# A change to a kernel

A Trainium2 kernel in raw Bass. Each change is traced through the code before it is run; then its result is given, and at the end why.

## The inputs

From the reference program:

~~~python
D_MODEL = 1024
BATCH = 1
SEQ = 256
DEPTH = 2
ROPE_THETA = 10000.0
MLA_HEADS = 8
MLA_NOPE_DIM = 64
MLA_ROPE_DIM = 32
MLA_V_DIM = 64
MLA_Q_RANK = 768
MLA_KV_RANK = 256
Q_BLOCK = 128
NSA_HEADS = 8
NSA_GROUPS = 2
NSA_HEADS_PER_GROUP = NSA_HEADS // NSA_GROUPS
NSA_HEAD_DIM = 64
CMP_BLOCK = 32
CMP_STRIDE = 16
CMP_HIDDEN = 2 * NSA_HEAD_DIM
SEL_BLOCK = 64
SEL_TOPN = 16
WINDOW = 512
NSA_Q_CHUNK = 64
FORCE_SCORE = 1e9
PEER_HEADS = 8
PEER_KEY_DIM = 128
PEER_N_KEYS = 128
PEER_N_EXPERTS = PEER_N_KEYS * PEER_N_KEYS
PEER_TOPK = 16
PEER_TOKEN_CHUNK = 128
DEEPNORM_ALPHA = (2 * DEPTH) ** 0.25
DEEPNORM_BETA = (8 * DEPTH) ** -0.25
LN_EPS = 1e-5
RMS_EPS = 1e-6
NEG_BIG = -1e30
MLA_MIX = MLA_HEADS * MLA_V_DIM
NSA_MIX = NSA_HEADS * NSA_HEAD_DIM
IN_WIDTHS = (MLA_Q_RANK, MLA_KV_RANK, MLA_ROPE_DIM, NSA_MIX,
             6 * NSA_GROUPS * NSA_HEAD_DIM, 3 * NSA_HEADS, 2 * D_MODEL)
IN_WIDTH = sum(IN_WIDTHS)
kernel_name = "hybrid_mla_nsa_peer_deepnorm"
~~~

The reference program's inputs, by name, type and shape:

~~~text
x: float32 [1, 256, 1024]
positions: int32 [1, 256]
ln_in_g: float32 [1024]
ln_in_b: float32 [1024]
w_in: float32 [2, 1024, 4408]
mla_q_norm: float32 [2, 768]
mla_w_uq: float32 [2, 768, 768]
mla_kv_norm: float32 [2, 256]
mla_w_ukv: float32 [2, 256, 1024]
nsa_cmp_k_pe: float32 [2, 32, 64]
nsa_cmp_k_w1: float32 [2, 2048, 128]
nsa_cmp_k_w2: float32 [2, 128, 64]
nsa_cmp_v_pe: float32 [2, 32, 64]
nsa_cmp_v_w1: float32 [2, 2048, 128]
nsa_cmp_v_w2: float32 [2, 128, 64]
w_branch_mla: float32 [2, 512, 1024]
w_branch_nsa: float32 [2, 512, 1024]
w_out: float32 [2, 1024, 1024]
ln1_g: float32 [2, 1024]
ln1_b: float32 [2, 1024]
peer_w_query: float32 [2, 1024, 1024]
peer_sub_keys: float32 [2, 8, 2, 128, 64]
peer_u: float32 [2, 16384, 1024]
peer_v: float32 [2, 16384, 1024]
ln2_g: float32 [2, 1024]
ln2_b: float32 [2, 1024]
~~~

## The kernel

This version passes the check below. Parts that the changes do not touch are left out, as marked.

~~~python
from contextlib import ExitStack
import numpy as np
import concourse.bass as bass
from concourse import mybir
F32 = mybir.dt.float32
F32R = mybir.dt.float32r
I32 = mybir.dt.int32
U32 = mybir.dt.uint32
BF16 = mybir.dt.bfloat16
ALU = mybir.AluOpType
ACT = mybir.ActivationFunctionType
AX = mybir.AxisListType
P = 128
SEQ, D, DEPTH = 256, 1024, 2
TT = SEQ // P
DK = D // P
HEADS = 8
NOPE, ROPE, VDIM = 64, 32, 64
QKD = NOPE + ROPE
Q_RANK, KV_RANK = 768, 256
HD = 64
GROUPS = 2
CMP_BLOCK, CMP_STRIDE = 32, 16
NCMP = (SEQ - CMP_BLOCK) // CMP_STRIDE + 1
NKEYS, TOPK = 128, 16
ALPHA = (2 * DEPTH) ** 0.25
LN_EPS, RMS_EPS, NEG = 1e-5, 1e-6, -1e30
MLA_SCALE, NSA_SCALE = QKD ** -0.5, HD ** -0.5
LOWEST = -3.0e38
TWO_PI = 2 * np.pi
PI_A = 6.28125
PI_B = np.round((TWO_PI - PI_A) * 2.0 ** 20) / 2.0 ** 20
PI_C = float(np.float32(TWO_PI - PI_A - PI_B))
ROUND = 12582912.0
C_KR = Q_RANK + KV_RANK
C_NQ = C_KR + ROPE
C_KV = C_NQ + HEADS * HD
C_NG = C_KV + 6 * GROUPS * HD
C_MG = C_NG + 3 * HEADS
GW = GROUPS * HD
COLS_A = [(C_NQ, 512), (C_KV, GW), (C_KV + 2 * GW, GW), (C_KV + 4 * GW, GW), (C_KV + 5 * GW, GW)]
ROT = HEADS + 3 * GROUPS
COLS_B = [(C_KV + GW, GW), (C_KV + 3 * GW, GW), (C_KR, ROPE), (C_NG, 3 * HEADS)]
WB = 2 * GW + ROPE + 3 * HEADS
SLOTS = 4
N_LAT, N_UQ, N_UKV, N_B, N_A, N_MG, N_BR, N_OUT, N_PQ = 8, 6, 2, 4, 8, 16, 8, 8, 8
MG_EARLY = 2
T_LAT = 0
T_UQ = T_LAT + N_LAT
T_B = T_UQ + N_UQ
T_UKV = T_B + N_B
T_MG = T_UKV + N_UKV
T_A = T_MG + MG_EARLY
T_MG2 = T_A + N_A
T_BR = T_MG2 + N_MG - MG_EARLY
MG_TILE = [T_MG + c for c in range(MG_EARLY)] + [T_MG2 + c for c in range(N_MG - MG_EARLY)]
T_OUT = T_BR + N_BR
T_PQ = T_OUT + N_OUT
FRONT = T_PQ + N_PQ
T_U = FRONT
T_V = T_U + NKEYS
NT = T_V + NKEYS
TURNS = NT // SLOTS
AHEAD = 3
assert NT % SLOTS == 0 and FRONT % SLOTS == 0
A_LAT, A_RMS, A_B, A_HID, A_KCVC, A_CS, A_ATT, A_BR, A_PQ, A_SCR, A_U, A_G = (
    0, 8, 10, 17, 19, 20, 24, 40, 48, 56, 64, 192)
ATT_ORDER = "F0 F1 O0 F2 O1 F3 O2 F4 F5 O3 F6 F7 O4 O5 O6 O7".split()
O_USE = [A_ATT + ATT_ORDER.index(f"O{k}") for k in range(8)]
MG_USE = [12, 13, 14, 15, 16, 18, 22, 23] + [A_ATT + ATT_ORDER.index(f"F{k}") for k in range(8)]
NACC = 256
R_RMS, R_HID, R_KCVC, R_CS, R_O, R_SCR, R_G = 0, 2, 3, 4, 6, 14, 22
NREADY = R_G + SEQ // 4
NG = SEQ // 4
HOTS = 4
X_XT, X_Q, X_K, X_NQ, X_KT, X_CD, X_PC, X_AT, X_XT2, X_PK = 0, 4, 8, 12, 16, 18, 20, 24, 42, 46
NTR = 48
W_UQ, W_UKV, W_A, W_OUT, W_V = range(5)
NWIDE = 5
R_LAT, R_LN1, R_LN2 = TT, TT + 1, 2 * TT + 1
OPEN = 1
UNITS = [("mla", 0), ("mla", 1), ("sel", 0), ("win", 0), ("sel", 1), ("win", 1)]
NU = len(UNITS) * TT
O_OF = [0, 1, 2, 2, 3, 3]
def unit(u):
    tt, i = divmod(u, len(UNITS))
    kind, hg = UNITS[i]
    tr = [X_AT + u] if tt == 0 else [X_AT + 6 + 2 * (u - 6), X_AT + 7 + 2 * (u - 6)]
    return kind, hg, tt, tt * 4 + O_OF[i], tr
class Steps:
    def __init__(self, eng, sem, base, per_pass, apart=None):
        self.eng, self.sem, self.base, self.per_pass, self.n = eng, sem, base, per_pass, 0
        self.apart = apart
    def link(self, ins):
        ins.then_inc(self.sem, 1)
        self.n += 1
        self.eng.wait_ge(self.sem, self.base + self.n)
        if self.apart is not None:
            self.eng.sem_inc(self.apart, 1)
    def mark(self, ins):
        ins.then_inc(self.sem, 1)
        self.n += 1
    def settle(self):
        self.eng.wait_ge(self.sem, self.base + self.n)
        if self.apart is not None:
            self.eng.sem_inc(self.apart, 1)
    def end(self):
        assert self.n == self.per_pass, (self.n, self.per_pass)
def build(nc, t, out):
    with ExitStack() as ctx:
        def sem(name):
            return ctx.enter_context(nc.semaphore(name))
        base = 16512
        def at(name, shape, dt, offset):
            return nc.alloc_sbuf_tensor_at(name, shape, dt, offset=base + offset)
        K = 1024
        big = at("big", [P, NKEYS, SEQ], F32, 0)
# ... lines 118 to 140 left out
        w1 = at("w1", [P, 2, 16, P], F32, 0)
        gates = at("gates", [P, 16, SEQ], F32, 88 * K)
        sq = at("sq", [P, 8, SEQ], F32, 104 * K)
        sc = at("sc", [P, 2, 4, SEQ], F32, 104 * K)
        pT = at("pT", [P, 2, 2, 512], F32, 112 * K)
        pcT = at("pcT", [16, HEADS, SEQ], F32, 120 * K)
        S0 = NKEYS - 16
        o = 128 * K
        xs = at("xs", [P, TT, D], F32, o)
        xT_hi = at("xT_hi", [P, DK, SEQ], F32R, o + 8 * K)
        xT_lo = at("xT_lo", [P, DK, SEQ], F32R, o + 16 * K)
        hot_i = at("hot_i", [P, HOTS, 4, P], F32, o + 8 * K)
        hot_j = at("hot_j", [P, HOTS, 4, P], F32, o + 16 * K)
        w_hi = at("w_hi", [P, SLOTS, SEQ], F32R, o + 16 * K)
        w_lo = at("w_lo", [P, SLOTS, SEQ], F32R, o + 20 * K)
        raw = at("raw", [P, SLOTS, 1024], F32, o + 24 * K)
        lo = at("lo", [P, SLOTS, 1024], F32R, o + 24 * K)
        hi = at("hi", [P, SLOTS, 1024], F32R, o + 40 * K)
        o += 56 * K
        where = [o]
        def small(name, shape, dt=F32):
            size = int(np.prod(shape[1:])) * (2 if dt == BF16 else 4)
            got = at(name, shape, dt, where[0])
            where[0] += (size + 31) // 32 * 32
            assert base + where[0] <= 229344
            return got
# ... lines 167 to 184 left out
        picksT = small("picksT", [P, 3, SEQ])
# ... lines 186 to 211 left out
        w2 = small("w2", [P, 2, HD])
        hid = small("hid", [P, 2, GROUPS * NCMP])
        kc = small("kc", [HD, GROUPS * NCMP])
        vc = small("vc", [16, GROUPS, HD])
        pos_i = small("pos_i", [P, TT], I32)
        pos_f = small("pos_f", [P, TT])
        freq = small("freq", [P, 48])
        ang = at("ang", [P, 4, TT, 48], F32, 0)
        warm = small("warm", [P, 2])
        acc = ctx.enter_context(nc.psum_tensor("acc", [P, 2, 512], F32))
        tr = ctx.enter_context(nc.psum_tensor("tr", [P, 2, 512], F32))
        wide = ctx.enter_context(nc.psum_tensor("wide", [P, TT, 1024], F32))
        loaded = [sem(f"loaded{s}") for s in range(SLOTS)]
        hi_done = sem("hi_done")
        lo_done = sem("lo_done")
        slot_free = [sem(f"slot_free{s}") for s in range(SLOTS)]
        acc_ready = sem("acc_ready")
        acc_read = [sem("acc_read0"), sem("acc_read1")]
        tr_ready = sem("tr_ready")
# ... lines 231 to 273 left out
        hot_i_odd = sem("hot_i_odd")
        hot_j_ready = sem("hot_j_ready")
        w_hi_done = sem("w_hi_done")
        w_lo_done = sem("w_lo_done")
        dve_step = sem("dve_step")
        route_step = sem("route_step")
        ln_step = sem("ln_step")
        pool_step = sem("pool_step")
        warm_step = sem("warm_step")
        stored = sem("stored")
        apart = sem("apart")
        block = ctx.enter_context(nc.Block())
        @block.sync
        def _(sp):
            for free in slot_free:
                sp.sem_inc(free, OPEN)
            sp.dma_start(pos_i[:], t["positions"]).then_inc(pos_loaded, 16)
            sp.dma_start(freq[:], t["freq"].partition_broadcast(P)).then_inc(pos_loaded, 16)
            for tt in range(TT):
                sp.dma_start(xs[:, tt], t["x"][:, tt]).then_inc(x_loaded[tt], 16)
            def load(l, src, first, turns):
                with sp.Fori(0, turns) as q:
                    for s in range(SLOTS):
                        turn = l * TURNS + (q + first // SLOTS)
                        sp.wait_ge(slot_free[s], OPEN + turn)
                        sp.dma_start(raw[:, s], src[l, q * SLOTS + s]).then_inc(loaded[s], 16)
            with sp.Fori(0, DEPTH) as l:
# ... lines 301 to 307 left out
        def _(pool):
            pst = Steps(pool, pool_step, 0, 10)
            def ln_load(i):
                for r in range(2):
                    pool.dma_start(ln_par[:, r], t["ln"][i, r].partition_broadcast(P)).then_inc(ln_loaded, 16)
# ... lines 313 to 327 left out
            def rsqrt(n, a, b):
                pool.wait_ge(var_ready, n + 1)
                nc.gpsimd.tensor_tensor(rstd[:, a:b], var[:, a:b], neg_half[:, a:b], ALU.pow).then_inc(rstd_ready, 1)
            for tt in range(TT):
                rsqrt(tt, tt, tt + 1)
            with pool.Fori(0, DEPTH) as l:
                pool.wait_ge(slot_free[SLOTS - 1], OPEN + l * TURNS)
                pool.dma_start(lat_g[:], t["lat_g"][l]).then_inc(small_loaded, 16)
                pool.dma_start(pe[:], t["cmp_pe"][l]).then_inc(small_loaded, 16)
                pool.dma_start(w2[:], t["cmp_w2"][l]).then_inc(small_loaded, 16)
                rsqrt(5 * l + R_LAT, 0, 2 * TT)
                pool.wait_ge(slot_free[(T_MG - 1) % SLOTS], OPEN + l * TURNS + (T_MG - 1) // SLOTS + 1)
                pool.dma_start(w1[:], t["cmp_w1"][l]).then_inc(w1_loaded, 16)
                pool.wait_ge(tr_ready, l * NTR + X_NQ)
# ... lines 342 to 353 left out
        def _(act):
            def split_hi(l, q, s):
                act.wait_ge(loaded[s], (l * TURNS + q + 1) * 16)
                nc.scalar.activation(hi[:, s], raw[:, s], ACT.Identity).then_inc(hi_done, 1)
            def tile_step(l, n):
                split_hi(l, (n + AHEAD) // SLOTS, (n + AHEAD) % SLOTS)
            def tile_used(l, q, s):
                act.wait_ge(slot_free[s], OPEN + l * TURNS + q + 1)
            def tr_copy(l, i, dst, src):
                act.wait_ge(tr_ready, l * NTR + i + 1)
                nc.scalar.activation(dst, src, ACT.Identity).then_inc(tr_read[i % 2], 1)
            def warm_up(func, n):
                nc.scalar.activation(warm[:, 1:2], warm[:, 0:1], func).then_inc(warm_step, 1)
                act.wait_ge(warm_step, n)
            act.wait_ge(consts_ready, 1)
            nc.scalar.activation(ident_r[:], ident[:], ACT.Identity).then_inc(masks_ready, 1)
# ... lines 370 to 373 left out
            with act.Fori(0, DEPTH) as l:
# ... lines 375 to 377 left out
                def transposed_hi(first, hi_first, dst):
                    for g in range(4):
                        act.wait_ge(tr_ready, l * NTR + first + g + 1)
                        nc.scalar.activation(dst(g), tr[:, (first + g) % 2].rearrange("p (c t) -> p c t", c=4),
                                             ACT.Identity).then_inc(tr_hi, 1)
                def xT_part(g):
                    tt, cg = divmod(g, 2)
                    return xT_hi[:, 4 * cg:4 * cg + 4, tt * P:(tt + 1) * P]
# ... lines 386 to 402 left out
                def gate_copy(c, split=True):
                    n, use = MG_TILE[c], MG_USE[c]
                    tile_used(l, n // SLOTS, n % SLOTS)
                    nc.scalar.activation(gates[:, c], acc[:, use % 2, :SEQ], ACT.Identity).then_inc(acc_read[use % 2], 1)
                    if split:
                        tile_step(l, n)
# ... lines 409 to 414 left out
                def heads_copy(i, part, width, bank, scale=1.0):
                    act.wait_ge(tr_ready, l * NTR + i + 1)
                    nc.scalar.activation(part, tr[:width, bank].rearrange("p (h t) -> p h t", h=4), ACT.Identity,
                                         scale=scale).then_inc(tr_read[bank], 1)
# ... lines 419 to 427 left out
                gate_copy(4)
                act.wait_ge(acc_ready, l * NREADY + R_HID + 1)
                nc.scalar.activation(hid[:], acc[:, A_HID % 2, :2 * GROUPS * NCMP].rearrange("p (c n) -> p c n", c=2),
                                     ACT.Gelu).then_inc(acc_read[A_HID % 2], 1)
                gate_copy(5)
                for tt in range(TT):
                    act.wait_ge(cmp_shifted, l * TT + tt + 1)
                    nc.scalar.activation(cs[:, tt, :, :NCMP], cs[:, tt, :, :NCMP], ACT.Exp).then_inc(cmp_exp, 1)
                gate_copy(6)
# ... lines 437 to 441 left out
                def copy_o(oi):
                    act.wait_ge(acc_ready, l * NREADY + R_O + oi + 1)
                    tt, i = divmod(oi, 4)
                    bank = O_USE[oi] % 2
                    nc.scalar.activation(oT_hi[:, i // 2, 2 * (i % 2):2 * (i % 2) + 2, tt * P:(tt + 1) * P],
                                         acc[:, bank, :256].rearrange("p (c t) -> p c t", c=2), ACT.Identity).then_inc(o_hi, 1)
                def copy_pT(u):
                    for kb, i in enumerate(unit(u)[4]):
                        if i % 2 == 0:
                            tr_copy(l, i, pT[:, u % 2, kb], tr[:, 0])
                def exp_scores(u):
                    tt = unit(u)[2]
                    if u >= 2:
                        act.wait_ge(tr_ready, l * NTR + unit(u - 2)[4][-1] + 1)
                    act.wait_ge(max_ready, l * NU + u + 1)
                    for h in range(4):
                        ins = nc.scalar.activation(sc[:, u % 2, h, :(tt + 1) * P],
                                                   wide[:, u % 2, 256 * h:256 * h + (tt + 1) * P],
                                                   ACT.Exp, bias=negmax[:, u % 2, h:h + 1],
                                                   accum_out=sums[:, u % 2, h:h + 1])
                    ins.then_inc(exp_ready, 1)
# ... lines 463 to 474 left out
                for b in range(2):
                    act.wait_ge(acc_read[b], OPEN + l * (NACC // 2) + A_BR // 2)
                g2 = gates[:].rearrange("p (b c) t -> p b c t", b=2)
                for q in range(4):
                    nc.scalar.activation(g2[:, :, 2 * q:2 * q + 2], g2[:, :, 2 * q:2 * q + 2],
                                         ACT.Sigmoid).then_inc(gates_ready, 1)
                for q in range(4):
                    for e in range(2):
                        tile_step(l, T_BR + 2 * q + e)
                    act.wait_ge(mix_sum, l * 4 + q + 1)
                    nc.scalar.activation(xT_hi[:, 2 * q:2 * q + 2], mix[:, q % 2, 0].rearrange("p (f t) -> p f t", f=2),
                                         ACT.Identity).then_inc(mix_hi, 1)
                for n in range(T_OUT, T_PQ):
                    tile_step(l, n)
                transposed_hi(X_XT2, 4, xT_part)
                warm_up(ACT.Gelu, l * 2 + 2)
                with act.Fori(0, N_PQ // SLOTS) as i:
                    for e in range(SLOTS):
                        tile_used(l, (i + (T_PQ + e) // SLOTS), (T_PQ + e) % SLOTS)
                        nc.scalar.activation(pqT[:, i * SLOTS + e], acc[:, e % 2, :SEQ],
                                             ACT.Identity).then_inc(acc_read[e % 2], 1)
                        split_hi(l, (i + (T_PQ + e + AHEAD) // SLOTS), (T_PQ + e + AHEAD) % SLOTS)
                for i in range(8):
                    c, p = divmod(i, 2)
                    act.wait_ge(acc_ready, l * NREADY + R_SCR + i + 1)
                    nc.scalar.activation(big[:, S0 + 4 * c:S0 + 4 * c + 4, p * P:(p + 1) * P],
                                         acc[:, p].rearrange("p (u n) -> p u n", u=4),
                                         ACT.Identity).then_inc(acc_read[p], 1)
                def gelu_tile(i, e):
                    n = T_U + e
                    tile_used(l, (i * 2 + n // SLOTS), n % SLOTS)
                    nc.scalar.activation(big[:, i * 8 + e], acc[:, e % 2, :SEQ], ACT.Gelu).then_inc(acc_read[e % 2], 1)
                def after_gelu(i, e):
                    n = T_U + e + AHEAD
                    split_hi(l, (i * 2 + n // SLOTS), n % SLOTS)
                with act.Fori(0, NKEYS // 8 - 1) as i:
                    for e in range(8):
                        gelu_tile(i, e)
                        after_gelu(i, e)
                for e in range(8):
                    gelu_tile(NKEYS // 8 - 1, e)
                    if e < 7:
                        after_gelu(NKEYS // 8 - 1, e)
                act.wait_ge(best_ready, l + 1)
                nc.scalar.activation(picks[:, 2], picks[:, 2], ACT.Exp).then_inc(gate_exp, 1)
                after_gelu(NKEYS // 8 - 1, 7)
                def distances(i, e):
                    act.wait_ge(acc_ready, l * NREADY + (R_G + 1 - HOTS) + (i * HOTS + e))
                    for r in range(4):
                        tok = i * (4 * HOTS) + (4 * e + r)
                        ins = nc.scalar.activation(hot_i[:, e % HOTS, r], iota[:], ACT.Abs,
                                                   bias=picksT[:, 0, bass.ds(tok, 1)], scale=-1.0)
                    ins.then_inc(distance_done, 1)
                def one_hot(i, e):
                    if e % 2 == 1:
                        return
                    act.wait_ge(distance_done, l * NG + (i * HOTS + (e + 1)))
                    nc.scalar.activation(hot_i[:, e], hot_i[:, e], ACT.Relu, bias=ones[:, 0:1],
                                         scale=-1.0).then_inc(hot_i_ready, 1)
                act.wait_ge(tr_read[X_PK % 2], OPEN + l * (NTR // 2) + NTR // 2)
                distances(0, 0)
                with act.Fori(0, NG // HOTS - 1) as i:
# ... lines 537 to 543 left out
                def split_w_hi(j, s):
                    nc.scalar.activation(w_hi[:, s], big[:, j], ACT.Identity).then_inc(w_hi_done, 1)
                for b in range(2):
                    act.wait_ge(acc_read[b], OPEN + l * (NACC // 2) + NACC // 2)
                for j in range(AHEAD):
                    split_w_hi(j, j)
# ... lines 550 to 557 left out
        def _(dve):
            def split_lo(l, q, s):
                dve.wait_ge(hi_done, l * NT + q * SLOTS + s + 1)
                nc.vector.tensor_tensor(lo[:, s], raw[:, s], hi[:, s].bitcast(F32), ALU.subtract).then_inc(lo_done, 1)
            def tile_step(l, n):
                split_lo(l, (n + AHEAD) // SLOTS, (n + AHEAD) % SLOTS)
            def tile_used(l, q, s):
                dve.wait_ge(slot_free[s], OPEN + l * TURNS + q + 1)
            def tr_copy(l, i, dst, src):
                dve.wait_ge(tr_ready, l * NTR + i + 1)
                nc.vector.tensor_copy(dst, src).then_inc(tr_read[i % 2], 1)
            def statistics(tt, chain):
                for c in range(2):
                    chain.link(nc.vector.bn_stats(stats[:, tt, c], xs[:, tt, 512 * c:512 * c + 512]))
                dve.sem_inc(apart, 1)
                chain.link(nc.vector.bn_aggr(mv[:, tt], stats[:, tt].rearrange("p c s -> p (c s)")))
            def normalise(tt, nth, loads, chain, meanwhile=None):
                nc.vector.tensor_scalar(var[:, tt:tt + 1], mv[:, tt, 1:2], LN_EPS, None, ALU.add).then_inc(var_ready, 1)
                dve.wait_ge(ln_loaded, loads)
                chain.link(nc.vector.scalar_tensor_tensor(out=xs[:, tt], in0=xs[:, tt], scalar=mv[:, tt, 0:1],
                                                          in1=ln_par[:, 0], op0=ALU.subtract, op1=ALU.mult))
                if meanwhile is not None:
                    meanwhile()
                dve.wait_ge(rstd_ready, nth + 1)
                nc.vector.scalar_tensor_tensor(out=xs[:, tt], in0=xs[:, tt], scalar=rstd[:, tt:tt + 1],
                                               in1=ln_par[:, 1], op0=ALU.mult, op1=ALU.add).then_inc(x_ready, 1)
            dve.sem_inc(mixed_ready, OPEN)
            tab = Steps(dve, tables_step, 0, 19)
# ... lines 586 to 597 left out
            tab.link(nc.vector.scalar_tensor_tensor(out=ang[:, 1], in0=ang[:, 0], scalar=-1.0, in1=ang[:, 0],
                                                    op0=ALU.mult, op1=ALU.max))
            nc.vector.tensor_scalar(ang[:, 1], ang[:, 1], -1.0, float(np.pi / 2), ALU.mult, ALU.add).then_inc(angles_ready, 1)
            chain = Steps(dve, ln_step, 0, TT * 4)
            for tt in range(TT):
# ... lines 603 to 621 left out
            with dve.Fori(0, DEPTH) as l:
                st = Steps(dve, dve_step, l * DVE_STEPS, DVE_STEPS)
                split_lo(l, 0, 0)
                def transposed_lo(first, hi_first, dst_hi, dst_lo):
                    for g in range(4):
                        dve.wait_ge(tr_hi, l * 8 + hi_first + g + 1)
                        nc.vector.tensor_tensor(dst_lo(g), tr[:, (first + g) % 2].rearrange("p (c t) -> p c t", c=4),
                                                dst_hi(g).bitcast(F32), ALU.subtract).then_inc(tr_read[(first + g) % 2], 1)
                def x_part(part):
                    def f(g):
                        tt, cg = divmod(g, 2)
                        return part[:, 4 * cg:4 * cg + 4, tt * P:(tt + 1) * P]
                    return f
                def rotate(dst, src, cos, sin, heads, width, tmp_a, tmp_b, release=None):
                    h = width // 2
                    a = tmp_a[:, :heads * width].rearrange("p (h d) -> p h d", d=width)
                    b = tmp_b[:, :heads * width].rearrange("p (h d) -> p h d", d=width)
                    full = [P, heads, width]
                    half = [P, heads, h]
                    st.link(nc.vector.tensor_tensor(a, src, cos.unsqueeze(1).broadcast_to(full), ALU.mult))
                    st.link(nc.vector.tensor_tensor(b[:, :, :h], src[:, :, h:], sin[:, :h].unsqueeze(1).broadcast_to(half), ALU.mult))
                    st.link(nc.vector.tensor_tensor(b[:, :, h:], src[:, :, :h], sin[:, h:].unsqueeze(1).broadcast_to(half), ALU.mult))
                    if release is not None:
                        release()
                    return nc.vector.tensor_tensor(dst, a, b, ALU.add)
# ... lines 647 to 707 left out
                    def release():
                        nc.vector.tensor_copy(v_win[:, tt], wide[:, tt, ROT * HD:]).then_inc(wide_read[tt], 1)
# ... lines 710 to 769 left out
                def largest(u):
                    keys_n = (unit(u)[2] + 1) * P
                    dve.wait_ge(wide_ready, l * NU + u + 1)
                    nc.vector.tensor_reduce(negmax[:, u % 2], wide[:, u % 2].rearrange("p (h k) -> p h k", h=4)[:, :, :keys_n],
                                            AX.X, ALU.max, negate=True).then_inc(max_ready, 1)
                def weights_out(u):
                    kind, hg, tt, oi, trs = unit(u)
                    dve.wait_ge(exp_ready, l * NU + u + 1)
                    st.link(nc.vector.reciprocal(recip[:, u % 2], sums[:, u % 2]))
                    if kind != "mla":
                        g = ngate[:, tt].rearrange("p (h b) -> p h b", b=3)[:, 4 * hg:4 * hg + 4, 1 if kind == "sel" else 2]
                        st.link(nc.vector.tensor_tensor(recip[:, u % 2], recip[:, u % 2], g, ALU.mult))
                    for h in range(4):
                        s = sc[:, u % 2, h, :(tt + 1) * P]
                        ins = nc.vector.tensor_scalar(s, s, recip[:, u % 2, h:h + 1], None, ALU.mult)
                    ins.then_inc(p_ready, 1)
                def copy_pT(u):
                    for kb, i in enumerate(unit(u)[4]):
                        if i % 2 == 1:
                            tr_copy(l, i, pT[:, u % 2, kb], tr[:, 1])
                def output_lo(oi):
                    tt, i = divmod(oi, 4)
                    bank = O_USE[oi] % 2
                    dve.wait_ge(o_hi, l * 8 + oi + 1)
                    part = (slice(None), i // 2, slice(2 * (i % 2), 2 * (i % 2) + 2), slice(tt * P, (tt + 1) * P))
                    nc.vector.tensor_tensor(oT_lo[part], acc[:, bank, :256].rearrange("p (c t) -> p c t", c=2),
                                            oT_hi[part].bitcast(F32), ALU.subtract).then_inc(acc_read[bank], 1)
# ... lines 797 to 809 left out
                def mixed_lo(q):
                    dve.wait_ge(mix_hi, l * 4 + q + 1)
                    nc.vector.tensor_tensor(xT_lo[:, 2 * q:2 * q + 2], mix[:, q % 2, 0].rearrange("p (f t) -> p f t", f=2),
                                            xT_hi[:, 2 * q:2 * q + 2].bitcast(F32), ALU.subtract).then_inc(mixed_ready, 1)
                for q in range(4):
                    for e in range(2):
# ... lines 816 to 826 left out
                    for e in range(2):
                        dve.wait_ge(acc_read[e], OPEN + l * (NACC // 2) + A_BR // 2 + q + 1)
                    nc.vector.tensor_tensor(mix[:, q % 2, 0], mix[:, q % 2, 0], mix[:, q % 2, 1], ALU.add).then_inc(mix_sum, 1)
                tile_step(l, T_OUT)
                mixed_lo(3)
                for n in range(T_OUT + 1, T_PQ - AHEAD):
                    tile_step(l, n)
                def add_and_norm(nth, last_tile, use, request, loads, meanwhile=None):
                    for tt in range(TT):
                        if tt == 0:
                            dve.wait_ge(half_ready, l * 2 + nth + 1)
                        else:
                            tile_used(l, last_tile // SLOTS, last_tile % SLOTS)
                        nc.vector.scalar_tensor_tensor(out=xs[:, tt], in0=xs[:, tt], scalar=ALPHA, in1=wide[:, tt],
                                                       op0=ALU.mult, op1=ALU.add).then_inc(wide_read[tt], 1)
                        dve.wait_ge(wide_read[tt], OPEN + l * NWIDE + use + 1)
                        statistics(tt, st)
                        normalise(tt, 5 * l + request + tt, loads, st, meanwhile if tt == TT - 1 else None)
# ... lines 845 to 851 left out
                for b in range(2):
                    dve.wait_ge(acc_read[b], OPEN + l * (NACC // 2) + A_U // 2)
                dve.sem_inc(apart, 1)
                def route(i, splits):
                    rt = Steps(dve, route_step, (l * 16 + i) * ROUTE_STEPS, ROUTE_STEPS, apart)
                    kk = [P, TOPK, TOPK]
                    k2 = [P, 2, TOPK, TOPK]
                    unit_places = picks[:, 0:2].rearrange("p a t (h k) -> p a (t h) k", k=TOPK)[:, :, i]
                    unit_gates = picks[:, 2].rearrange("p t (h k) -> p (t h) k", k=TOPK)[:, i]
                    stages = [
                        [lambda: nc.vector.tensor_copy(r_s[:].rearrange("p a n -> p (a n)"), big[:, i + S0])],
                        [lambda p=p: nc.vector.max(r_v[:, p, 0:8], r_s[:, p]) for p in range(2)],
                        [lambda p=p: nc.vector.match_replace(r_s2[:, p], r_v[:, p, 0:8], r_s[:, p], LOWEST) for p in range(2)]
                        + [lambda p=p: nc.vector.max_index(r_i[:, p, 0:8], r_v[:, p, 0:8], r_s[:, p]) for p in range(2)],
                        [lambda p=p: nc.vector.max(r_v[:, p, 8:16], r_s2[:, p]) for p in range(2)],
                        [lambda: nc.vector.tensor_tensor(
                            r_c[:].rearrange("p (a b) -> p a b", a=TOPK), r_v[:, 0].unsqueeze(2).broadcast_to(kk),
                            r_v[:, 1].unsqueeze(1).broadcast_to(kk), ALU.add)]
                        + [lambda p=p: nc.vector.max_index(r_i[:, p, 8:16], r_v[:, p, 8:16], r_s2[:, p]) for p in range(2)],
                        [lambda: nc.vector.max(r_best[:, 0:8], r_c[:]), lambda: nc.vector.tensor_copy(r_if[:], r_i[:])],
                        [lambda: nc.vector.match_replace(r_c2[:], r_best[:, 0:8], r_c[:], LOWEST),
                         lambda: nc.vector.max_index(r_pos[:, 0:8], r_best[:, 0:8], r_c[:])],
                        [lambda: nc.vector.max(r_best[:, 8:16], r_c2[:])],
                        [lambda: nc.vector.max_index(r_pos[:, 8:16], r_best[:, 8:16], r_c2[:]),
                         lambda: nc.vector.tensor_scalar(unit_gates, r_best[:], r_best[:, 0:1], None, ALU.subtract)],
                        [lambda: nc.vector.tensor_scalar(r_ab[:, 0], r_pos[:], 4, None, ALU.logical_shift_right),
                         lambda: nc.vector.tensor_scalar(r_ab[:, 1], r_pos[:], 15, None, ALU.bitwise_and)],
                        [lambda: nc.vector.tensor_copy(r_abf[:], r_ab[:])],
                        [lambda: nc.vector.tensor_tensor(
                            r_eq[:], r_abf[:].unsqueeze(3).broadcast_to(k2),
                            iota[:, :TOPK].unsqueeze(1).unsqueeze(1).broadcast_to(k2), ALU.is_equal)],
                        [lambda: nc.vector.tensor_tensor(
                            r_eq[:], r_eq[:], r_if[:].unsqueeze(2).broadcast_to(k2), ALU.mult)],
                        [lambda: nc.vector.tensor_reduce(unit_places, r_eq[:], AX.X, ALU.add)],
                    ]
                    assert sum(map(len, stages)) == ROUTE_STEPS
                    split_after = [round((len(stages) - 1) * (e + 0.5) / 8) for e in range(8)]
                    for g, stage in enumerate(stages):
                        for ins in stage:
                            rt.mark(ins())
                        for e in range(splits):
                            if split_after[e] == g:
                                after_route(i, e)
                        rt.settle()
                    rt.end()
                def after_route(i, e):
                    n = T_U + e + AHEAD
                    split_lo(l, (i * 2 + n // SLOTS), n % SLOTS)
                with dve.Fori(0, NKEYS // 8 - 1) as i:
                    route(i, 8)
                route(NKEYS // 8 - 1, 8 - AHEAD)
                nc.vector.tensor_copy(gsum[:, 0:1], gsum[:, 0:1]).then_inc(best_ready, 1)
                nc.vector.tensor_copy(places_b[:], picks[:, 1]).then_inc(whole_ready, 1)
                tr_copy(l, X_PK, picksT[:, 0:2], tr[:, X_PK % 2].rearrange("p (k t) -> p k t", k=2))
                after_route(NKEYS // 8 - 1, 5)
                dve.wait_ge(gate_exp, l + 1)
                g = picks[:, 2].rearrange("p t (h k) -> p (t h) k", k=TOPK)
                st.link(nc.vector.tensor_reduce(gsum[:], g, AX.X, ALU.add))
                st.link(nc.vector.reciprocal(gsum[:], gsum[:]))
                nc.vector.tensor_tensor(g, g, gsum[:].unsqueeze(2).broadcast_to([P, TT * HEADS, TOPK]),
                                        ALU.mult).then_inc(picks_ready, 1)
                after_route(NKEYS // 8 - 1, 6)
                tr_copy(l, X_PK + 1, picksT[:, 2], tr[:, (X_PK + 1) % 2, :SEQ])
                for b in range(2):
                    dve.wait_ge(tr_read[b], OPEN + l * (NTR // 2) + NTR // 2)
                dve.sem_inc(apart, 1)
                def gated_rows(i, e):
                    dve.wait_ge(acc_ready, l * NREADY + (R_G + 1 - HOTS) + (i * HOTS + e))
                    dve.wait_ge(apart_j_ready, l * NG + (i * HOTS + (e + 1)))
                    nc.vector.scalar_tensor_tensor(
                        out=hot_j[:, e % HOTS], in0=wide[:, e % HOTS // 2, 512 * (e % 2):512 * (e % 2) + 512].rearrange("p (t j) -> p t j", t=4),
                        scalar=0.0, in1=picksT[:, 2, bass.ds(i * (4 * HOTS) + 4 * e, 4)].unsqueeze(2).broadcast_to([P, 4, P]),
                        op0=ALU.is_equal, op1=ALU.mult).then_inc(hot_j_ready, 1)
                def one_hot(i, e):
                    dve.wait_ge(distance_done, l * NG + (i * HOTS + (e + 1)))
                    nc.vector.tensor_scalar(hot_i[:, e], hot_i[:, e], 0.0, None, ALU.is_equal).then_inc(hot_i_odd, 1)
                def gate_gelu(i, e):
                    dve.wait_ge(acc_ready, l * NREADY + R_G + 1 + (i * HOTS + e))
                    part = big[:, :, bass.ds(i * (4 * HOTS) + 4 * e, 4)].rearrange("p j t -> p t j")
                    nc.vector.tensor_tensor(part, acc[:, e % 2].rearrange("p (t j) -> p t j", t=4), part,
                                            ALU.mult).then_inc(acc_read[e % 2], 1)
                gated_rows(0, 0)
                after_route(NKEYS // 8 - 1, 7)
                gated_rows(0, 1)
                with dve.Fori(0, NG // HOTS - 1) as i:
                    for e in range(HOTS):
                        gated_rows(i, e + 2)
                        if e % 2 == 0:
                            one_hot(i, e + 1)
                        gate_gelu(i, e)
                for e in range(HOTS):
                    if e + 2 < HOTS:
# ... lines 944 to 947 left out
                def split_w_lo(nth, j, s):
                    dve.wait_ge(w_hi_done, l * NKEYS + nth + 1)
                    nc.vector.tensor_tensor(w_lo[:, s], big[:, j], w_hi[:, s].bitcast(F32), ALU.subtract).then_inc(w_lo_done, 1)
                for b in range(2):
                    dve.wait_ge(acc_read[b], OPEN + l * (NACC // 2) + NACC // 2)
                for j in range(AHEAD):
                    split_w_lo(j, j, j)
# ... lines 955 to 965 left out
        def _(pe_):
            mm = nc.tensor.matmul
            def tile_ready(l, q, s):
                pe_.wait_ge(lo_done, l * NT + q * SLOTS + s + 1)
            def acc_free(l, use):
                pe_.wait_ge(acc_read[use % 2], OPEN + l * (NACC // 2) + use // 2)
            def tr_free(l, use):
                pe_.wait_ge(tr_read[use % 2], OPEN + l * (NTR // 2) + use // 2)
            def wide_free(l, use):
                for tt in range(TT):
                    pe_.wait_ge(wide_read[tt], OPEN + l * NWIDE + use)
            def columns_tile(s, xh, xl, bank):
                for k in range(DK):
                    c = slice(k * P, (k + 1) * P)
                    dst = acc[:, bank, :SEQ]
                    mm(dst, lo[:, s, c], xh[:, k], start=k == 0, stop=False)
                    mm(dst, hi[:, s, c], xl[:, k], start=False, stop=False)
                    ins = mm(dst, hi[:, s, c], xh[:, k], start=False, stop=k == DK - 1)
                ins.then_inc(slot_free[s], 1)
            def rows_tile(s, ah, al, first, last, width, offsets, tts=range(TT)):
                for tt in tts:
                    tok = slice(tt * P, (tt + 1) * P)
                    for k, (a, w) in enumerate(((al, hi), (ah, lo), (ah, hi))):
                        for h, off in enumerate(offsets):
                            ins = mm(wide[:, tt, 512 * h:512 * h + width], a[:, tok], w[:, s, off:off + width],
                                     start=first and k == 0, stop=last and k == 2)
                if TT - 1 in tts:
                    ins.then_inc(slot_free[s], 1)
                elif last:
                    ins.then_inc(half_ready, 1)
# ... lines 996 to 999 left out
            with pe_.Fori(0, DEPTH) as l:
                def transpose_x(first, nth):
                    for g in range(4):
                        tt, cg = divmod(g, 2)
                        pe_.wait_ge(x_ready, nth + tt + 1)
                        tr_free(l, first + g)
                        for c in range(4):
                            ins = nc.tensor.transpose(tr[:, (first + g) % 2, c * P:(c + 1) * P],
                                                      xs[:, tt, (4 * cg + c) * P:(4 * cg + c + 1) * P], ident[:])
                        ins.then_inc(tr_ready, 1)
                def xT_written(first):
                    for b in range(2):
                        pe_.wait_ge(tr_read[b], OPEN + l * (NTR // 2) + first // 2 + 2)
# ... lines 1013 to 1027 left out
                def latent_ready(c):
                    pe_.wait_ge(acc_read[c % 2], OPEN + l * (NACC // 2) + (A_LAT + c) // 2 + 1)
                wide_free(l, W_UQ)
                for c in range(N_UQ):
# ... lines 1032 to 1037 left out
                for q in range(N_B):
# ... lines 1039 to 1041 left out
                    for kk in range(2):
                        k = 2 * q + kk
                        c = slice(kk * WB, (kk + 1) * WB)
                        for tt in range(TT):
# ... lines 1046 to 1049 left out
                            ins = mm(dst, xT_hi[:, k, tok], hi[:, s, c], start=False, stop=k == DK - 1)
                    ins.then_inc(slot_free[s], 1)
                wide_free(l, W_UKV)
                for c in range(N_UKV):
# ... lines 1054 to 1057 left out
                def gate_tile(c):
                    n = MG_TILE[c]
                    acc_free(l, MG_USE[c])
                    tile_ready(l, n // SLOTS, n % SLOTS)
                    columns_tile(n % SLOTS, xT_hi, xT_lo, MG_USE[c] % 2)
# ... lines 1063 to 1069 left out
                def transpose_heads(use, sources, rows):
                    tr_free(l, use)
                    pe_.sem_inc(apart, 1)
                    for j, src in enumerate(sources):
                        ins = nc.tensor.transpose(tr[:rows, use % 2, j * P:(j + 1) * P], src, ident[:])
                    ins.then_inc(tr_ready, 1)
# ... lines 1076 to 1143 left out
                def transpose_p(u):
                    kind, hg, tt, oi, trs = unit(u)
                    pe_.wait_ge(p_ready, l * NU + u + 1)
                    for kb, use in enumerate(trs):
                        transpose_heads(use, [sc[:, u % 2, h, kb * P:(kb + 1) * P] for h in range(4)], P)
# ... lines 1149 to 1154 left out
                    def out(h):
                        return acc[(h % 2) * HD:(h % 2) * HD + HD, bank, (h // 2) * P:(h // 2 + 1) * P]
                    def pairs(x):
                        return [x[:, par::2] for par in range(2)]
# ... lines 1159 to 1191 left out
                for b in range(2):
                    pe_.wait_ge(acc_read[b], OPEN + l * (NACC // 2) + A_BR // 2)
                for c in range(N_BR):
                    n = T_BR + c
# ... lines 1196 to 1198 left out
                    for f in range(2):
                        for k in range(4):
# ... lines 1201 to 1204 left out
                            ins = mm(dst, hi[:, s, w], oT_hi[:, c % 2, k], start=False, stop=k == 3)
                    ins.then_inc(slot_free[s], 1)
                wide_free(l, W_OUT)
                for k in range(N_OUT - SLOTS):
# ... lines 1209 to 1221 left out
                with pe_.Fori(0, N_PQ // SLOTS) as i:
                    for e in range(SLOTS):
                        s, q = (T_PQ + e) % SLOTS, (T_PQ + e) // SLOTS
                        pe_.wait_ge(acc_read[e % 2], OPEN + l * (NACC // 2) + (i * 2 + (A_PQ + e) // 2))
                        tile_ready(l, (i + q), s)
                        columns_tile(s, xT_hi, xT_lo, e % 2)
                pe_.wait_ge(keys_loaded, l * 16 + 16)
                for b in range(2):
                    pe_.wait_ge(acc_read[b], OPEN + l * (NACC // 2) + A_SCR // 2)
                for c in range(4):
                    for p in range(2):
# ... lines 1233 to 1235 left out
                            tt, h = divmod(4 * c + r, HEADS)
                            ins = mm(acc[:, p, r * P:(r + 1) * P], pqT[rows, h, tt * P:(tt + 1) * P], keys[rows, h],
                                     start=True, stop=True)
                        ins.then_inc(acc_ready, 1)
                with pe_.Fori(0, NKEYS // 8) as i:
                    for e in range(8):
                        s, q = (T_U + e) % SLOTS, (T_U + e) // SLOTS
                        pe_.wait_ge(acc_read[e % 2], OPEN + l * (NACC // 2) + (i * 4 + (A_U + e) // 2))
                        tile_ready(l, (i * 2 + q), s)
                        columns_tile(s, xT_hi, xT_lo, e % 2)
                pe_.wait_ge(best_ready, l + 1)
                transpose_heads(X_PK, [picks[:, a, tt] for a in range(2) for tt in range(TT)], P)
                pe_.wait_ge(picks_ready, l + 1)
                transpose_heads(X_PK + 1, [picks[:, 2, tt] for tt in range(TT)], P)
                pe_.wait_ge(whole_ready, 3 + l + 1)
                for b in range(TT):
                    pe_.wait_ge(wide_read[b], OPEN + l * NWIDE + W_V)
                def apart_j(tt, i, e):
                    dst = wide[:, e // 2, 512 * (e % 2):512 * (e % 2) + 512].rearrange("p (t j) -> p t j", t=4)
                    mm(dst, places_b[:, tt], ident_b[:, bass.ds(i * (4 * HOTS) + 4 * e, 4)].unsqueeze(2).broadcast_to([P, 4, P]),
                       start=True, stop=False)
                    mm(dst, ones_b[0:1], minus_iota[0:1].unsqueeze(1).broadcast_to([1, 4, P]),
                       start=False, stop=True).then_inc(apart_j_ready, 1)
                def gates_of(i, e):
                    pe_.wait_ge(acc_read[e % 2], OPEN + l * (NACC // 2) + (i * 2 + (A_G + e) // 2))
                    if e % 2 == 0:
                        pe_.wait_ge(hot_i_ready, l * (NG // 2) + (i * 2 + (e // 2 + 1)))
                    else:
                        pe_.wait_ge(hot_i_odd, l * (NG // 2) + (i * 2 + (e // 2 + 1)))
                    pe_.wait_ge(hot_j_ready, l * NG + (i * HOTS + (e + 1)))
                    for r in range(4):
                        ins = mm(acc[:, e % 2, r * P:(r + 1) * P], hot_i[:, e, r], hot_j[:, e, r], start=True, stop=True)
                    ins.then_inc(acc_ready, 1)
                def step(i, nxt):
                    for e in range(HOTS):
                        gates_of(i, e)
                        if nxt is not None:
                            apart_j(*nxt, e)
# ... lines 1274 to 1284 left out
                def v_tile(i, e, first, last, tts=range(TT)):
                    s, q = (T_V + e) % SLOTS, (T_V + e) // SLOTS
                    pe_.wait_ge(w_lo_done, l * NKEYS + (i * SLOTS + (e + 1)))
                    tile_ready(l, (i + q), s)
                    rows_tile(s, w_hi[:, s], w_lo[:, s], first, last, 512, (0, 512), tts)
# ... lines 1290 to 1297 left out
DVE_STEPS = 74
ROUTE_STEPS = 25
def lay_out(a):
    L = DEPTH
    w_in = a["w_in"]
    def columns(w, first, width=P):
        part = w[:, first:first + width]
        return part.reshape(-1, P, width).transpose(1, 0, 2).reshape(P, -1)
# ... lines 1306 to 1329 left out
    def odd_even(x, width):
        return x.reshape(L, 16, 2, HD, width).transpose(0, 2, 3, 1, 4).reshape(L, P, 16, width)
# ... lines 1332 to 1348 left out
def kernel(**inputs):
    import concourse.bacc as bacc
    from concourse.bass_utils import run_bass_kernel_spmd
    arrays = lay_out({k: np.asarray(v) for k, v in inputs.items()})
    nc = bacc.Bacc("TRN2", target_bir_lowering=False, num_devices=1)
    t = {k: nc.dram_tensor(f"in_{k}", v.shape, mybir.dt.from_np(v.dtype), kind="ExternalInput").ap()
         for k, v in arrays.items()}
    out = nc.dram_tensor("out_0", (P, TT, D), F32, kind="ExternalOutput").ap()
    build(nc, t, out)
    r = run_bass_kernel_spmd(nc, [{f"in_{k}": v for k, v in arrays.items()}], core_ids=[0])
    return r.results[0]["out_0"].transpose(1, 0, 2).reshape(1, SEQ, D)
~~~

## The check

Each version is built for the chip and then run in the instruction-level simulator with its race detector on. The run must end, and the outputs must be finite and agree with the reference within bounds. A version can fail by a data race, a semaphore race, a deadlock, NaN or inf, wrong values, a read of memory that it has not written, or a refusal by the build. The simulator fills memory that was never written with NaN and refuses most reads of bytes that still belong to an earlier tile.

## Change 1, to the kernel above

~~~diff
--- before.py
+++ after.py
@@ -147,6 +147,7 @@
         S0 = NKEYS - 16
         o = 128 * K
         xs = at("xs", [P, TT, D], F32, o)
+        xT = at("xT", [P, 2, DK, SEQ], F32R, o + 8 * K)
         xT_hi = at("xT_hi", [P, DK, SEQ], F32R, o + 8 * K)
         xT_lo = at("xT_lo", [P, DK, SEQ], F32R, o + 16 * K)
         hot_i = at("hot_i", [P, HOTS, 4, P], F32, o + 8 * K)
@@ -218,6 +219,7 @@
         freq = small("freq", [P, 48])
         ang = at("ang", [P, 4, TT, 48], F32, 0)
         warm = small("warm", [P, 2])
+        cross = picksT[:, 0:2]
         acc = ctx.enter_context(nc.psum_tensor("acc", [P, 2, 512], F32))
         tr = ctx.enter_context(nc.psum_tensor("tr", [P, 2, 512], F32))
         wide = ctx.enter_context(nc.psum_tensor("wide", [P, TT, 1024], F32))
@@ -280,6 +282,8 @@
         ln_step = sem("ln_step")
         pool_step = sem("pool_step")
         warm_step = sem("warm_step")
+        cross_ready = sem("cross_ready")
+        gelu_done = sem("gelu_done")
         stored = sem("stored")
         apart = sem("apart")
         block = ctx.enter_context(nc.Block())
@@ -500,21 +504,26 @@
                     nc.scalar.activation(big[:, S0 + 4 * c:S0 + 4 * c + 4, p * P:(p + 1) * P],
                                          acc[:, p].rearrange("p (u n) -> p u n", u=4),
                                          ACT.Identity).then_inc(acc_read[p], 1)
-                def gelu_tile(i, e):
+                def cross_copy(i, e):
                     n = T_U + e
                     tile_used(l, (i * 2 + n // SLOTS), n % SLOTS)
-                    nc.scalar.activation(big[:, i * 8 + e], acc[:, e % 2, :SEQ], ACT.Gelu).then_inc(acc_read[e % 2], 1)
+                    nc.scalar.activation(cross[:, e % 2], acc[:, e % 2, SEQ:], ACT.Identity).then_inc(cross_ready, 1)
+                def gelu(i, e):
+                    act.wait_ge(acc_read[e % 2], OPEN + l * (NACC // 2) + (i * 4 + ((A_U + e) // 2 + 1)))
+                    nc.scalar.activation(big[:, i * 8 + e], big[:, i * 8 + e], ACT.Gelu).then_inc(gelu_done, 1)
                 def after_gelu(i, e):
                     n = T_U + e + AHEAD
                     split_hi(l, (i * 2 + n // SLOTS), n % SLOTS)
                 with act.Fori(0, NKEYS // 8 - 1) as i:
                     for e in range(8):
-                        gelu_tile(i, e)
+                        cross_copy(i, e)
                         after_gelu(i, e)
+                        gelu(i, e)
                 for e in range(8):
-                    gelu_tile(NKEYS // 8 - 1, e)
+                    cross_copy(NKEYS // 8 - 1, e)
                     if e < 7:
                         after_gelu(NKEYS // 8 - 1, e)
+                    gelu(NKEYS // 8 - 1, e)
                 act.wait_ge(best_ready, l + 1)
                 nc.scalar.activation(picks[:, 2], picks[:, 2], ACT.Exp).then_inc(gate_exp, 1)
                 after_gelu(NKEYS // 8 - 1, 7)
@@ -894,23 +903,32 @@
                                 after_route(i, e)
                         rt.settle()
                     rt.end()
-                def after_route(i, e):
+                def sum_tile(i, e):
+                    dve.wait_ge(cross_ready, l * NKEYS + (i * 8 + (e + 1)))
+                    nc.vector.tensor_tensor(big[:, i * 8 + e], acc[:, e % 2, :SEQ], cross[:, e % 2],
+                                            ALU.add).then_inc(acc_read[e % 2], 1)
+                def next_lo(i, e):
                     n = T_U + e + AHEAD
                     split_lo(l, (i * 2 + n // SLOTS), n % SLOTS)
+                def after_route(i, e):
+                    sum_tile(i, e)
+                    next_lo(i, e)
                 with dve.Fori(0, NKEYS // 8 - 1) as i:
                     route(i, 8)
                 route(NKEYS // 8 - 1, 8 - AHEAD)
                 nc.vector.tensor_copy(gsum[:, 0:1], gsum[:, 0:1]).then_inc(best_ready, 1)
                 nc.vector.tensor_copy(places_b[:], picks[:, 1]).then_inc(whole_ready, 1)
+                after_route(NKEYS // 8 - 1, 5)
+                for e in range(6, 8):
+                    sum_tile(NKEYS // 8 - 1, e)
                 tr_copy(l, X_PK, picksT[:, 0:2], tr[:, X_PK % 2].rearrange("p (k t) -> p k t", k=2))
-                after_route(NKEYS // 8 - 1, 5)
                 dve.wait_ge(gate_exp, l + 1)
                 g = picks[:, 2].rearrange("p t (h k) -> p (t h) k", k=TOPK)
                 st.link(nc.vector.tensor_reduce(gsum[:], g, AX.X, ALU.add))
                 st.link(nc.vector.reciprocal(gsum[:], gsum[:]))
                 nc.vector.tensor_tensor(g, g, gsum[:].unsqueeze(2).broadcast_to([P, TT * HEADS, TOPK]),
                                         ALU.mult).then_inc(picks_ready, 1)
-                after_route(NKEYS // 8 - 1, 6)
+                next_lo(NKEYS // 8 - 1, 6)
                 tr_copy(l, X_PK + 1, picksT[:, 2], tr[:, (X_PK + 1) % 2, :SEQ])
                 for b in range(2):
                     dve.wait_ge(tr_read[b], OPEN + l * (NTR // 2) + NTR // 2)
@@ -931,7 +949,8 @@
                     nc.vector.tensor_tensor(part, acc[:, e % 2].rearrange("p (t j) -> p t j", t=4), part,
                                             ALU.mult).then_inc(acc_read[e % 2], 1)
                 gated_rows(0, 0)
-                after_route(NKEYS // 8 - 1, 7)
+                dve.wait_ge(gelu_done, l * NKEYS + NKEYS)
+                next_lo(NKEYS // 8 - 1, 7)
                 gated_rows(0, 1)
                 with dve.Fori(0, NG // HOTS - 1) as i:
                     for e in range(HOTS):
@@ -981,6 +1000,12 @@
                     mm(dst, lo[:, s, c], xh[:, k], start=k == 0, stop=False)
                     mm(dst, hi[:, s, c], xl[:, k], start=False, stop=False)
                     ins = mm(dst, hi[:, s, c], xh[:, k], start=False, stop=k == DK - 1)
+                ins.then_inc(slot_free[s], 1)
+            def expert_tile(s, bank):
+                for k in range(DK):
+                    c = slice(k * P, (k + 1) * P)
+                    mm(acc[:, bank].rearrange("p (a t) -> p a t", a=2), hi[:, s, c], xT[:, :, k], start=k == 0, stop=False)
+                    ins = mm(acc[:, bank, SEQ:], lo[:, s, c], xT[:, 0, k], start=False, stop=k == DK - 1)
                 ins.then_inc(slot_free[s], 1)
             def rows_tile(s, ah, al, first, last, width, offsets, tts=range(TT)):
                 for tt in tts:
@@ -1242,7 +1267,7 @@
                         s, q = (T_U + e) % SLOTS, (T_U + e) // SLOTS
                         pe_.wait_ge(acc_read[e % 2], OPEN + l * (NACC // 2) + (i * 4 + (A_U + e) // 2))
                         tile_ready(l, (i * 2 + q), s)
-                        columns_tile(s, xT_hi, xT_lo, e % 2)
+                        expert_tile(s, e % 2)
                 pe_.wait_ge(best_ready, l + 1)
                 transpose_heads(X_PK, [picks[:, a, tt] for a in range(2) for tt in range(TT)], P)
                 pe_.wait_ge(picks_ready, l + 1)
~~~

### Trace

1. Hunks in order.
- `xT` [P,2,DK,SEQ] F32R at o+8K: 16 KiB, plane 0 over `xT_hi`, plane 1 over `xT_lo`.
- `cross = picksT[:, 0:2]`: a view, no new space.
- New semaphores `cross_ready`, `gelu_done`.
- ScalarE: `gelu_tile` becomes `cross_copy` (acc[:, e%2, 256:512] to `cross[:, e%2]`) and `gelu` (in place on `big[:, i*8+e]`).
- VectorE: new `sum_tile` writes `big[:, i*8+e]` and takes over the `acc_read[e%2]` increment; the tail is reordered.
- VectorE: `gelu_done` wait before `next_lo(15, 7)`.
- TensorE: `expert_tile` replaces `columns_tile` in the U loop.

2. Arithmetic. Per k the first matmul writes [128, 2, 256] = 512 fp32, one bank: columns 0:256 get hi·xh, columns 256:512 get hi·xl. The second adds lo·xh to 256:512. `start=k == 0` sits on the whole-bank matmul only. The Trainium skill ("PSUM — Partial Sum Buffer") states that a first matmul sets the written bits of the columns it writes, so the second one accumulates. `sum_tile` adds the halves and gives the three old terms. It has one PSUM input and one SBUF input, both at partition 0, which is legal.

3. The name `xT`. No printed line writes under it: `transposed_hi(X_XT2, 4, xT_part)` writes `xT_hi`, and `transposed_lo` writes `xT_lo`. Offsets match: plane 1 starts at 8K + 8·256·4 = 16K. The dtype is F32R in all three. Does a read under a third name count as another tile's bytes? The printed code already aliases by address (`raw`/`lo`), but `raw` and `lo` are each read under the name that wrote them. Here they are not, and the Trainium skill does not say. This stays an open risk of a stale-read refusal. Ordering itself holds: the PQ tiles, earlier in TensorE's queue, already read the same bytes, and their wait is in lines left out.

4. Counts, l=0. T_U = FRONT = 8+6+4+2+2+8+14+8+8+8 = 68, A_U = 64. Let j = 8i+e.
- TensorE tile j waits `acc_read[j%2] >= 1 + 32 + j//2`.
- `gelu` j waits `acc_read[j%2] >= 1 + 32 + j//2 + 1`. For j=0: 34, met by sum 0. For j=127: 1+60+(71//2+1) = 97 = 33+64, met by sum 127.
- `sum_tile` j waits `cross_ready >= j+1`; 128 increments per layer. `gelu_done` also reaches 128.
- Sums per layer: 15·8 + 5 + 1 + 2 = 128; `next_lo` calls: 120+5+1+1+1 = 128. Totals on `acc_read` are unchanged.

5. Reuse of `cross[:, e%2]` and the bank. `cross_copy` j waits `slot_free` from tile j. Tile j waited for sum j-2, which read `cross[:, j%2]`. The write is ordered. ScalarE's read of the bank precedes VectorE's through `cross_ready`, and tile j+2 follows sum j, so no two engines share the bank at once.

6. Deadlock in the steady state. ScalarE order: cross j, `split_hi` of tile j+3, gelu j. VectorE order: sum j, `split_lo` of tile j+3. `split_hi(j+3)` needs slot (j+3)%4, freed by tile j-1 and reloaded. Sum j needs cross j only. Tile j+1 needs lo(j+1), issued after sum j-2. No cycle forms.

7. Deadlock in the tail. VectorE finishes `route(15, 5)`, signals `best_ready`, then runs sums 125, 126, 127 before `tr_copy(X_PK)`. Tile 127 needs lo(127) = `next_lo(15, 4)` and sum 125, both earlier. `next_lo(15, 5)` needs hi of tile T_V, issued by ScalarE after cross 125. TensorE transposes X_PK only after tile 127, and `gate_exp` follows gelu 127. `next_lo(15, 6)` needs `after_gelu(15, 6)`, issued before gelu 126. All waits are met.

8. `big` rows against routing. S0 = 112, and `route(i)` copies `big[:, 112+i]` in stage 0. Row 112 is first written by sum 112 in `route(14)`. `split_after` starts at round(13·0.5/8) = 1, after the `settle` of stage 0. Rows 112 to 119 were read by routes 0 to 7. Row 126 is read in `route(14)` and written after `route(15)`; row 127 is read in stage 0 of `route(15)`, settled, and written in the tail. Rows 120 to 124 were read by routes 8 to 12. The ScalarE score copies into these rows are covered by the printed wait `acc_read[b] >= OPEN + ... + A_U // 2`. Each reader is followed by a settle before the write.

9. `cross` against `picksT` in the tail. `tr_copy(l, X_PK, picksT[:, 0:2], ...)` writes the bytes that sum 126 and sum 127 read, on the same engine, directly after them. Is that write ordered behind the reads?
- Its only wait is `tr_ready >= l*NTR + X_PK + 1`. The transpose waits on `best_ready` (incremented before sum 125), on `tr_free`, and follows tile 127 in TensorE's queue.
- Tile 127 waited `acc_read[1] >= 1+60+35 = 96`, which is sum 125. Tile 126 waited for sum 124. Nothing on TensorE waits for sum 126 or 127 before that transpose.
- VectorE does not wait on `acc_read` between sum 127 and the copy; the wait at NACC//2 comes much later.
- ScalarE's writes are covered: VectorE waited `cross_ready >= 128`.
So only queue order separates sum 127's read of `picksT[:, 1]` from the overwrite. The Trainium skill ("VectorE: DVE Perf Modes") states that the drain is not a visibility fence and that an instruction that is not held starts before earlier ones finish; it measures read-after-write only. Its hold model applies to differing start quadrants, and all operands here start at partition 0. No line orders completion of sums 126 and 127 before the write.

10. A comparison within the passing code: `rotate` links every step before releasing, and `add_and_norm` waits on its own `wide_read` increment before `statistics`. These are mostly read-after-write guards and do not settle how a same-engine write-after-read is judged. In `route`, `r_s` and `r_v` are overwritten only after a `settle`. No printed VectorE write-after-read without a wait was found in the old code, except possibly `mix`, whose lines are left out.

11. Remaining places. `gate_gelu` reads and writes `big` after `gelu_done >= 128`, so all gelus precede it. In layer 1, `cross_copy` 0 overwrites `picksT[:, 0]`, read by `distances` of layer 0; `distance_done` feeds TensorE's `gates_of`, which precedes tile 0 of the next layer. `hot_i` writes over plane 0 follow `tr_read[0]`, after the X_PK transpose, which completes after tile 127 since matmuls complete in order.

12. Weighing. Values, counts and liveness hold. The unnamed-writer read of `xT` in step 3 would be met first but rests on unknown behaviour. The pair in step 9 occurs on every schedule with no semaphore between the read and the overwrite. The forecast is a data race on `picksT[:, 0:2]` between `sum_tile(15, 6..7)` and `tr_copy(X_PK)`, with a pass as the alternative if queue order is accepted there.

Verdict before the run: it fails with a data race (chance of passing: 36 in 100).

### Result

The version read memory that it had not written, or went out of bounds.

~~~text
RuntimeError: Attempt to read data for sbuf tensor xT_80 (id: 37) accessed memory that's potentially conflicting with
  - xT_hi_81 (line 115, 
~~~

## Trying a fix

Step 3 found it: the refused read is of `xT_80` (id 37), by `expert_tile`; the bytes belong to `xT_hi_81`, line 115, where the message is cut. Writers and readers need one tensor, so `xT_hi` and `xT_lo`, the same slip, become views of `xT`.

~~~diff
--- before.py
+++ after.py
@@ -149,6 +149,6 @@
         xs = at("xs", [P, TT, D], F32, o)
         xT = at("xT", [P, 2, DK, SEQ], F32R, o + 8 * K)
-        xT_hi = at("xT_hi", [P, DK, SEQ], F32R, o + 8 * K)
-        xT_lo = at("xT_lo", [P, DK, SEQ], F32R, o + 16 * K)
+        xT_hi = xT[:, 0]
+        xT_lo = xT[:, 1]
         hot_i = at("hot_i", [P, HOTS, 4, P], F32, o + 8 * K)
         hot_j = at("hot_j", [P, HOTS, 4, P], F32, o + 16 * K)
~~~

Both planes keep their addresses, 8 KiB each, and every write through `xT_hi` or `xT_lo` now belongs to `xT`, so the read in `expert_tile` meets its own tensor. Left-out uses likely only slice these names, which a view allows. The overlaps with `hot_i`, `hot_j`, `w_hi` and `w_lo` stay as they were. The main risk is the unwaited overwrite of `cross` by `tr_copy(l, X_PK, ...)` from step 9, which the refusal may have hidden. Chance of passing: 66 in 100.

The patched version failed with a data race.

~~~text
RaceCondition: Single-core race (core 0)
WRITE(picksT_106) without proper synchronization with prior op READ(picksT_106) which is DVE instruction #983, but this WRITE is only synchronized with DVE instructions through #982.
Prior Instruction I-3163 : DVE TensorTensor wait:S[cross_ready]>=R[DVE_tmp_3160] out=[dt.float32@big_49_set+32512:[[32768, 128], [1, 256]]] in=[dt.float32@acc_set+512:[[1024, 128], [1, 256]], dt.float32@picksT_106_set+256:[[768, 128], [1, 256]]] op=AluOpType.add  update:S[acc_read1]++1
Current Instruction I-3167 : DVE TensorCopy wait:S[tr_ready]>=R[DVE_tmp_3164] out=[dt.float32@picksT_106_set:[[768, 128], [1, 512]]] in=[dt.float32@tr_set:[[1024, 128], [1, 512]]]  update:S[tr_read0]++1
~~~

### A second try, on top of the first

The first fault is gone: no refusal of `xT` remains, and the race foreseen in step 9, which it hid, now shows. Prior instruction `I-3163`, DVE #983, is `sum_tile(15, 7)`: 32512 is 127·256, and offset 256 is `cross[:, 1]`. Current instruction `I-3167` is `tr_copy(l, X_PK, ...)`, which overwrites those bytes knowing DVE only through #982. Its `tr_ready` wait reaches back to tile 127, which waited for sum 125. Sum 126 is covered otherwise: `gelu(15, 6)` waits for it before `cross_copy(15, 7)`, whose `cross_ready` increment sum 127 awaits. The copy, moved behind the sums by change 1, must therefore wait for sum 127's own increment of `acc_read[1]`: `OPEN + l * (NACC // 2) + A_G // 2`, 97 at l=0. The next copy writes only `picksT[:, 2]`, so it needs no such wait.

~~~diff
--- before.py
+++ after.py
@@ -922,4 +922,5 @@
                 for e in range(6, 8):
                     sum_tile(NKEYS // 8 - 1, e)
+                dve.wait_ge(acc_read[1], OPEN + l * (NACC // 2) + A_G // 2)
                 tr_copy(l, X_PK, picksT[:, 0:2], tr[:, X_PK % 2].rearrange("p (k t) -> p k t", k=2))
                 dve.wait_ge(gate_exp, l + 1)
~~~

Uses 0 to 191 put 96 releases on bank 1, so with `OPEN` the count of 97 arrives exactly with sum 127, already issued: the wait cannot hang. Later increments by `gate_gelu` come after it, so the wait itself should not race. No totals change. What remains is a fault that this race hid, in the gate phase or in layer 1, where `xT` and `hot_i` take turns on the same bytes; that seems less likely than a pass. Chance of passing: 80 in 100.

The patched version passed the check.

The run confirms both edits together; the patched version was not run on a chip, and the wait was not run without the views. The views change names only, so they meet the check and leave the program as it was. The wait cures the race: it holds VectorE until sum 127 completes, the one sum whose read no earlier wait covered. No part of the change is given up.

## Why change 1 failed

The rule comes from the check's description: the simulator refuses most reads of bytes that still belong to an earlier tile, here by the tensor's name. `columns_tile` was safe on these bytes because it read them as `xT_hi` and `xT_lo`, the names that wrote them. Only the checker objects: the bytes read are the intended ones.

The second fault has its own rule: on VectorE, issue order alone does not order a write behind an earlier instruction's read; the race detector asks for a wait or an explicit drain that covers that read's completion. Before the change no VectorE instruction read `picksT[:, 0:2]` in the U phase, so the copy had no such read to follow.

The trace in hindsight. Step 3 found the cause: "No printed line writes under it", and it noted that `raw` and `lo` are read under the names that wrote them. It then left "an open risk". Step 12 repeated this as "would be met first but rests on unknown behaviour". The first half was true and the second false: the check's description states the refusal. `xT` is read in `expert_tile`, from the first of the 128 U tiles, while the pair of step 9 belongs to the last two. Step 12 ranked the later fault above the earlier one.

The counts of steps 4 and 9 (68, 34, 97, 96, 128) recount correctly. The run after the first patch bore out step 9 for sum 127. Its "No line orders completion of sums 126 and 127" is false for sum 126, which is ordered through ScalarE, so step 12's `sum_tile(15, 6..7)` names one sum too many. The patched version waits for sum 127 alone and passes.

To carry over. When a change reads bytes through a tensor placed with `alloc_sbuf_tensor_at` over bytes that other tensors hold, check that the bytes read were last written through that same tensor or a view of it. Otherwise expect, for most reads, the simulator's refusal at that read, ahead of any later fault.
